# A change to a kernel

A Trainium2 kernel in raw Bass. Each change is traced through the code before it is run; then its result is given, and at the end why.

## The inputs

From the reference program:

~~~python
D_MODEL = 1024
BATCH = 1
SEQ = 1024
DEPTH = 2
CHUNK = 64
HEAD_DIM = 64
A_Q_HEADS = 6
A_KV_HEADS = 2
A_GROUP = A_Q_HEADS // A_KV_HEADS
WINDOW = 128
A_PREV_CHUNKS = WINDOW // CHUNK - 1
A_BAND = (A_PREV_CHUNKS + 1) * CHUNK
B_HEADS = 6
B_QK_DIM = 32
B_V_DIM = 2 * B_QK_DIM
Q_BLOCK = 128
POOL_WINDOWS = (2, 4, 8, 16)
C_GROUPS = len(POOL_WINDOWS)
C_GROUP_DIM = 64
A_WIDTH = A_Q_HEADS * HEAD_DIM
B_WIDTH = B_HEADS * B_V_DIM
C_WIDTH = C_GROUPS * C_GROUP_DIM
MIX_WIDTH = A_WIDTH + B_WIDTH + C_WIDTH
IN_SPLITS = (A_Q_HEADS * HEAD_DIM, A_KV_HEADS * HEAD_DIM, A_KV_HEADS * HEAD_DIM,
             B_HEADS * 2 * B_QK_DIM, B_HEADS * 2 * B_QK_DIM, B_WIDTH, C_WIDTH)
IN_WIDTH = sum(IN_SPLITS)
IN_OFFSETS = tuple(int(v) for v in np.cumsum(IN_SPLITS)[:-1])
N_REL_BUCKETS = 32
REL_MAX_DISTANCE = 128
N_ATTN_HEADS = A_Q_HEADS + B_HEADS
D_FF = 2816
CONV_WIDTH = 3
LN_EPS = 1e-5
SUBLN_EPS = 1e-5
NEG_INF = -1e30
ALPHA = (2 * DEPTH) ** 0.25
def setup_inputs(seed: int = 0) -> dict:
    key = jax.random.key(seed)
    ks = jax.random.split(key, 24)
    f32 = jnp.float32
    nrm = lambda k, shape, sc: jax.random.normal(k, shape, f32) * sc
    return {
        'x': nrm(ks[0], (BATCH, SEQ, D_MODEL), 1.0),
        'w_in': nrm(ks[1], (DEPTH, D_MODEL, IN_WIDTH), D_MODEL ** -0.5),
        'a_sink': nrm(ks[2], (DEPTH, A_Q_HEADS), 0.5),
        'lam_q1': nrm(ks[3], (DEPTH, B_QK_DIM), 0.1),
        'lam_k1': nrm(ks[4], (DEPTH, B_QK_DIM), 0.1),
        'lam_q2': nrm(ks[5], (DEPTH, B_QK_DIM), 0.1),
        'lam_k2': nrm(ks[6], (DEPTH, B_QK_DIM), 0.1),
        'b_subln_g': 1.0 + nrm(ks[7], (DEPTH, B_V_DIM), 0.02),
        'c_pool_w': nrm(ks[8], (DEPTH, C_GROUPS, C_GROUP_DIM, C_GROUP_DIM), C_GROUP_DIM ** -0.5),
        'c_scale': 1.0 + nrm(ks[9], (DEPTH, C_WIDTH), 0.1),
        'w_o': nrm(ks[10], (DEPTH, MIX_WIDTH, D_MODEL), BETA * MIX_WIDTH ** -0.5),
        'ln1_g': 1.0 + nrm(ks[11], (DEPTH, D_MODEL), 0.02),
        'ln1_b': nrm(ks[12], (DEPTH, D_MODEL), 0.02),
        'w_up': nrm(ks[13], (DEPTH, D_MODEL, 2 * D_FF), D_MODEL ** -0.5),
        'conv_w': nrm(ks[14], (DEPTH, CONV_WIDTH, 2 * D_FF), CONV_WIDTH ** -0.5),
        'conv_b': nrm(ks[15], (DEPTH, 2 * D_FF), 0.02),
        'w_down': nrm(ks[16], (DEPTH, D_FF, D_MODEL), BETA * D_FF ** -0.5),
        'ln2_g': 1.0 + nrm(ks[17], (DEPTH, D_MODEL), 0.02),
        'ln2_b': nrm(ks[18], (DEPTH, D_MODEL), 0.02),
        'rel_bias': nrm(ks[19], (N_REL_BUCKETS, N_ATTN_HEADS), 0.5),
    }
def setup_inputs(seed=0):
    import zlib
    import numpy as np
    out = dict(_drawn_inputs(seed))
    spreads = {}
    factors = {'a_sink': 8.0,
     'lam_q1': 8.0,
     'lam_k1': 3.223,
     'lam_q2': 3.785,
     'lam_k2': 3.257,
     'b_subln_g': 8.0,
     'conv_b': 6.463}
    for name, (base, spread) in spreads.items():
        noise = np.random.default_rng([zlib.crc32(name.encode()), seed]).standard_normal(out[name].shape)
        drawn = base * np.exp(spread * noise) if base else spread * noise
        out[name] = jnp.asarray(drawn.astype(out[name].dtype))
    for name, factor in factors.items():
        out[name] = (out[name] * factor).astype(out[name].dtype)
    return out
~~~

## The kernel

This version passes the check below. Parts that the changes do not touch are left out, as marked.

~~~python
import math
from contextlib import ExitStack
import numpy as np
import concourse.bass as bass
from concourse import mybir
F32 = mybir.dt.float32
F32R = mybir.dt.float32r
I32 = mybir.dt.int32
ALU = mybir.AluOpType
ACT = mybir.ActivationFunctionType
AX = mybir.AxisListType
P = 128
DEPTH, S, D = 2, 1024, 1024
KT = D // P
HALF = 512
HT = HALF // P
HD = 64
A_HEADS, B_HEADS, QK = 6, 6, 32
PAIRS = 3
A_W, KV_W, B_W, C_W = 384, 128, 384, 256
COL_AQ, COL_AK, COL_AV = 0, A_W, A_W + KV_W
COL_BQ = A_W + 2 * KV_W
COL_BK, COL_BV = COL_BQ + B_W, COL_BQ + 2 * B_W
COL_C = COL_BQ + 3 * B_W
D_FF = 2816
FT = D_FF // P
GROUPS = FT // 2
POOL_WINDOWS = (2, 4, 8, 16)
PADC = 16
NEAR = 256
REL = 384
BUCKETS, MAX_DISTANCE = 32, 128
ALPHA = (2 * DEPTH) ** 0.25
SCALE_A, SCALE_B = HD ** -0.5, QK ** -0.5
EPS = 1e-5
MASKED = -1e30
LAM_INIT = [0.8 - 0.6 * math.exp(-0.3 * l) for l in range(DEPTH)]
SLOTS = 4
UNITS = 48
PARTS = 4
TAP = [0, 44, 128]
LN_G, LN_B = [88, 104], [96, 112]
CONV_B, C_SCALE, SUB_G = 172, 216, 218
SINK, NEG_SINK, NEG_LAM = 224, 230, 236
NPRM = 256
STACKED = ((0, 0, 1), (0, 1, 0))
def unit_of(u):
    head, n = divmod(u, 2 * HT)
    kind, t = ("b", n) if n < HT else ("a", n - HT)
    return kind, head if kind == "b" else head // 2 + PAIRS * (head % 2), t
def head_of_b(u):
    return u // (2 * HT)
def project(l, h):
    def p(*names):
        out = []
        for n in names:
            if (l, h) == (0, 1):
                out += [("Pp", l, h, n, part) for part in range(PARTS - 1)]
            out.append(("P", l, h, n))
        return out
    values = [("V", l, h, i) for i in range(HT)]
    def c(*steps):
        return [("CW", l, h, *step) for step in steps]
    def r(i):
        return [("LR", l - 1, h, 1, i)] if l > 0 else []
# ... lines 66 to 84 left out
def mixing(l, h):
    return [("MR", l, h)] + [("M", l, h, i) for i in range(HT + 1)] + [("O", l, h, c, q) for c in range(2) for q in range(HT)]
def norm(l, h, w):
    out = [("LM", l, h, w)]
    if (l, w) == (DEPTH - 1, 1):
        return out + [("LF", l, h, i) for i in range(HT)]
    out += [("LZ", l, h, w, i) for i in range(HT)]
    return out + [("LO", l, h, w, j) for j in range(KT // 2)] + [("LE", l, h, w)]
def feed_forward(l, h):
    downs = [("D", l, h, g, d) for g in range(GROUPS) for d in range(KT)]
    out = [("H", l)] * h
    for n in range(2 * FT):
        out += [("U", l, h, n // 2, n % 2, part) for part in range(PARTS)]
        if n < HT:
            out.append(("LR", l, h, 0, n))
        if n >= 6:
            out += downs[2 * (n - 6):2 * (n - 5)]
    return out + [("UE", l, h)] + downs[2 * (2 * FT - 6):]
def share(e):
    kind = e[0]
# ... lines 105 to 108 left out
        wide = width_of(h, min(u, UNITS - 1))[1] / HALF
# ... lines 110 to 112 left out
    if kind in ("A1", "AT", "AW"):
# ... lines 114 to 123 left out
def length(e):
    return {"U": 4 / PARTS, "P": 4 / PARTS, "V": 4 / PARTS, "Pp": 4 / PARTS, "D": 1.0}.get(e[0], 0.0)
def merge(main, other, until=1.0):
    out, n, had = [], 0, 0.0
    each = until * sum(map(length, main)) / sum(map(share, other))
    due = 0.0
    for e in main:
        while n < len(other) and due + share(other[n]) * each <= had + 1e-9:
            due += share(other[n]) * each
            out.append(other[n])
            n += 1
        out.append(e)
        had += length(e)
    return out + other[n:]
def stages():
    first = project(0, 0)
    bias = [("R", n) for n in range(12)]
# ... lines 141 to 158 left out
def width_of(h, u):
    kind, head, t = unit_of(u)
    last = h * HT + t
    lo = 0 if kind == "b" else max(0, last - 1)
    return lo, (last + 1 - lo) * P
def unseen(h, u):
    kind, head, t = unit_of(u)
    return HD if kind == "a" and h * HT + t > 0 else 0
def two_step(e):
    return e[2] == 1 and unit_of(e[3])[0] == "b"
def ring_of(e):
    kind = e[0]
    if kind == "U":
        return f"d{BANK[e[:5]]}"
    if kind in ("R", "D", "AV") or (kind in ("P", "W") and e[1] == 0):
        return f"d{BANK[e]}"
    if kind in ("P", "W"):
        order = ("c0", "bq0", "bk0", 0, "c1", "bq1", "bk1", "bq2", 1, "bk2", "ak")
        if e[3] in order:
            return ("sb", "tb")[order.index(e[3]) % 2]
        return "tb" if e[3] == "aq2" else "sb"
    if kind == "X":
        return ("sb", "tb")[e[2] % 2]
    if kind in ("A1", "A2"):
        return "sb"
    if kind == "AT":
        return "tb"
    if kind == "M":
        return ("sb", "tb")[e[3] % 2]
    return ("sb", "tb")[e[4] % 2]
def last_of_head(e):
    kind, l, h, u = e
    if kind == "A1" and two_step(e):
        return None
    head, n = divmod(u, 2 * HT)
    if n == HT - 1 and head + 1 < B_HEADS:
        return "stacks", head + 1
    if n == 2 * HT - 1 and head % 2 == 1 and head + 1 < B_HEADS:
        return "table", (head + 1) // 2
    return None
def gains_load(e):
    return e[0] == "D" and e[1] < DEPTH - 1 and e[3:] == (GROUPS - 1, 0)
def signals(e):
    kind = e[0]
    if kind in ("R", "D", "AV"):
        r = ring_of(e)
        out = {r + "_full": 1, r + "_free": 1}
        if gains_load(e):
            out["gb_in"] = 32
        return out
# ... lines 209 to 247 left out
    if kind in ("A1", "A2"):
# ... lines 249 to 262 left out
        return {"onorm": HT}
    if kind == "M":
        i = e[3]
        if i == HT:
            return {ring_of(("M", 0, 0, i - 1)) + "_free": 1, "m_hi": 1, "mixed": 1, "gb_in": 32}
        out = {ring_of(e) + "_full": 1, "m_hi": 1}
        if i >= 1:
            out[ring_of(("M", 0, 0, i - 1)) + "_free"] = 1
        return out
    if kind == "LZ":
        return {"zn": 1}
    if kind == "LO":
        r = ring_of(e)
        out = {r + "_full": 1, r + "_free": 1, "xh": 1}
        if e[4] >= 1:
            out["xl"] = 1
        return out
    if kind == "LE":
        return {"xl": 1}
    if kind == "LF":
        return {"out_ready": 1, "stored": 16}
    if kind == "U":
        f, v, part = e[3:]
        if part < PARTS - 1:
            return {}
        out = {ring_of(e) + "_full": 1, ring_of(e) + "_free": 1, "tap0": 1}
        if v == 1:
            out["gate"] = 1
# ... lines 291 to 298 left out
EVENTS = stages()
AT = {e: n for n, e in enumerate(EVENTS)}
assert len(AT) == len(EVENTS)
def place_banks():
    bank, read = {}, [-1] * 4
    for e in EVENTS:
        kind, keys = e[0], []
        if kind in ("R", "D", "AV") or (kind in ("P", "W") and e[1] == 0 and e not in bank):
# ... lines 307 to 325 left out
BANK = place_banks()
def full(e):
    return ring_of(e) + "_full"
def free(e):
    return ring_of(e) + "_free"
def totals():
    out, now = [], {}
    for e in EVENTS:
        for name, by in signals(e).items():
            now[name] = now.get(name, 0) + by
        out.append(dict(now))
    return out
TOTALS = totals()
def after(e, name):
    return TOTALS[AT[e]].get(name, 0)
def before(e, name):
    return TOTALS[AT[e] - 1].get(name, 0) if AT[e] else 0
def normed(l, h):
    return ("LE", l - 1, h, 1)
def tiles_of(e):
    if e[0] == "Pp":
        return [("P",) + e[1:4]] if e[4] == 0 else []
    if e[0] == "P" and e[1:3] == (0, 1):
        return []
    if e[0] in ("P", "V", "O") or (e[0] == "U" and e[5] == 0):
        return [e]
    if e[0] == "D" and e[4] % 4 == 0:
        return [e]
    return []
def ends(tile):
    kind = tile[0]
# ... lines 357 to 370 left out
    return tile, ring_of(tile) + "_full"
def place_tiles():
    tiles = [t for e in EVENTS for t in tiles_of(e)]
    slots, held = {}, [None] * SLOTS
    former = {}
    for t in tiles:
        n = min(range(SLOTS), key=lambda n: -1 if held[n] is None else AT[ends(held[n])[0]])
        slots[t], former[t], held[n] = n, held[n], t
    return tiles, slots, former
TILES, SLOT, FORMER = place_tiles()
NUMBER = {t: n for n, t in enumerate(TILES)}
def dmas(tile):
    return 2 if tile[0] == "V" or (tile[0] == "P" and tile[3][:2] == "aq") else 1
class Count:
    def __init__(self, sem, n=0):
        self.sem, self.n = sem, n
    def up(self, by=1):
        self.n += by
        return self.n
def inverse_root(eng, h, tmp, dst, done):
    y, t = tmp
    guess = 0x5F3759DF - 0.5 * (2.0 ** 31 + 2.0 ** 23)
    done(eng.tensor_scalar(y.bitcast(I32), h.bitcast(I32), -0.5, guess, ALU.mult, ALU.add))
    for n in range(3):
        done(eng.tensor_tensor(t, y, y, ALU.mult))
        done(eng.tensor_tensor(t, t, h, ALU.mult))
        done(eng.scalar_tensor_tensor(dst if n == 2 else y, t, 1.5, y, ALU.add, ALU.mult))
def encoder(nc, x, w_in, a_sink, lam_q1, lam_k1, lam_q2, lam_k2, b_subln_g, c_pool_w, c_scale, w_o,
            ln1_g, ln1_b, w_up, conv_w, conv_b, w_down, ln2_g, ln2_b, rel_bias,
            onehot, mask_a, mask_b, pool_ratio, identity, out, rep_dram, near_dram, prm_dram):
    with ExitStack() as ctx:
# ... lines 402 to 404 left out
        def sb(name, cols, dt=F32):
            total[0] += cols * 4
            return nc.alloc_sbuf_tensor_at(name, [P, cols], dt, offset=base + total[0] - cols * 4)
        def over(name, at, cols, dt=F32):
            return nc.alloc_sbuf_tensor_at(name, [P, cols], dt, offset=base + at)
        x_hi, x_lo, x_res, mid, hi_at, mid_at = {}, {}, {}, {}, {}, {}
# ... lines 411 to 433 left out
        pool_tail = sb("pool_tail", 2 * PADC)[:, :].rearrange("p (c t) -> p c t", c=2)
        conv_tail = sb("conv_tail", 2 * 2 * FT)[:, :].rearrange("p (c t) -> p c t", t=2)
        tail_part = sb("tail_part", 48)[:, 0:2 * FT]
        far = sb("far", 8)[:, :]
        ust = sb("ust", 128)[:, :].rearrange("p (n c) -> p n c", n=8)
        rst = sb("rst", 4 * HT * B_HEADS)[:, :].rearrange("p (n c) -> p n c", n=4)
        bn = sb("bn", 2 * HT * 12)[:, :].rearrange("p (h n c) -> p h n c", h=2, n=HT)
        mv = sb("mv", 8)[:, :].rearrange("p (n c) -> p n c", n=4)
        lst = sb("lst", 24)[:, :].rearrange("p (n c) -> p n c", c=4)
        stage_qk, o_tok, pooled, c_mix, hid, normal, gains, x_in = {}, {}, {}, {}, {}, {}, {}, {}
        for h in (0, 1):
            stage_qk[h] = over(f"stage_qk{h}", mid_at[h], 2048, F32R)[:, :]\
                .rearrange("p (n v s) -> p n v s", n=2, v=2)
            o_tok[h] = mid[h][:, 0:3072].rearrange("p (t c) -> p t c", t=HT)
            pooled[h] = mid[h][:, 2048:3072].rearrange("p (c s) -> p c s", c=2)
            c_mix[h] = mid[h][:, 3072:4096].rearrange("p (c s) -> p c s", c=2)
            hid[h] = over(f"hid{h}", mid_at[h], 4096, F32R)[:, :]\
                .rearrange("p (g j v s) -> p g j v s", g=2, j=2, v=2)
            normal[h] = mid[h][:, 0:2048].rearrange("p (j n s) -> p j n s", j=2, n=2)
# ... lines 453 to 477 left out
        qk_dram = nc.dram_tensor("qk_scratch", (2, PAIRS, 2, P, S), F32, kind="Internal").ap()
        near_rows = near_dram.rearrange("a b c p n -> (a b c) p n")
        pt = ctx.enter_context(nc.psum_tensor("psum", [P, 8 * HALF], F32))
        ps = pt[:, :]
        bank_of = {"sb": 4, "tb": 6}
        def d_bank(n):
            return ps[:, n * HALF:(n + 1) * HALF]
        def wide(ring):
            return ps[:, bank_of[ring] * HALF:(bank_of[ring] + 2) * HALF]
        def ring_bank(e):
            r = ring_of(e)
            if r[0] == "d":
                return d_bank(int(r[1]))
            if e[0] == "P" and e[3] == "aq1":
                return wide(r)[:, HALF:]
            return wide(r)[:, 0:HALF]
        s = {n: ctx.enter_context(nc.semaphore(n)) for n in (
            *(f"d{n}_{what}" for n in range(4) for what in ("full", "free")), "sb_full", "sb_free", "tb_full", "tb_free", "v_used",
            "o_used", "gb_in", "res_in", "xl", "xh", "pooled", "part_hi", "parts_outFalse", "parts_outTrue", "stacked", "tb_landed",
            "ta_landed", "a_ready", "probs", "weights", "onorm", "m_hi", "mixed", "zn",
            "out_ready", "stored", "tap0", "history", "gate", "prod", "hid_high", "hid_low",
            "w_ready", "w_high", "dve_done", "ident_in", "small", "ratio_in", "stage_in", "pool_zero", "pool_w_in",
            "rep_ready", "rep_stored", "near_landed", "near_masked", "near_stored",
            "lam_sum", "lam_exp", "prm_made", "ends_in")}
        landed = [ctx.enter_context(nc.semaphore(f"landed{n}")) for n in range(SLOTS)]
        x_landed = [ctx.enter_context(nc.semaphore(f"x_landed{n}")) for n in range(S // P)]
        def prm(l, c, n=1):
            return prm_all[:, l, c:c + n]
        def e_of(h, u, m, width):
            at = (u % 4 * 2 + m) * HALF if h == 0 else (u % 3 if m == 0 else 3) * S
            return e_buf[h][:, at:at + width]
        def bias_table(l, h, u, width):
            kind, head, t = unit_of(u)
            if kind == "b":
                return table_b[h][:, S - width:]
            return table_a[h][:, head // PAIRS, NEAR - width:]
        def keys_of_a(e, copy):
            for a in range(2):
                rows = slice(HD * a, HD * (a + 1))
                if e[2] == 0:
                    copy(k_a[rows, a, 0:P], ring_bank(e)[rows, HALF - P:])
                i = copy(k_a[rows, a, P:], ring_bank(e)[rows, :])
            return i
# ... lines 521 to 528 left out
        def _(sp):
# ... lines 530 to 568 left out
            def fill_free(e):
                while filled[0] < len(TILES):
                    former = FORMER[TILES[filled[0]]]
                    if former is not None and (e is None or AT[ends(former)[0]] > AT[e]):
                        break
                    fill(filled[0])
                    filled[0] += 1
# ... lines 576 to 588 left out
            def residual_in(h):
                for t in range(HT):
                    sp.dma_start(x_res[h][:, t, :], x_rows[HT * h + t]).then_inc(s["res_in"], 16)
            def gains_in(l, h, w):
                for n, v in enumerate(((ln1_g, ln1_b), (ln2_g, ln2_b))[w]):
                    sp.dma_start(gains[h][:, n:n + 1, :], v[l:l + 1].partition_broadcast(P)).then_inc(s["gb_in"], 16)
            for e in EVENTS:
# ... lines 596 to 601 left out
                elif e[0] == "M" and e[3] == HT:
                    sp.wait_ge(s["mixed"], after(e, "mixed"))
                    gains_in(e[1], e[2], 0)
                elif gains_load(e):
# ... lines 606 to 608 left out
                if e[0] == "P" and e[3][0] == "b":
                    l, h, what = e[1], e[2], e[3]
                    ring = ring_of(e)
                    name = "parts_out" + str(what[1] == "k")
                    sp.wait_ge(s[ring + "_free"], after(e, ring + "_free"))
                    for v in range(2):
                        sp.dma_start(qk_dram[int(what[1] == "k"), int(what[2]), v, :, h * HALF:(h + 1) * HALF],
# ... lines 616 to 628 left out
                elif e[0] == "LF":
                    h, i = e[2], e[3]
                    sp.wait_ge(s["out_ready"], after(e, "out_ready"))
                    sp.dma_start(out_rows[HT * h + i], x_res[h][:, i, :]).then_inc(s["stored"], 16)
            sp.wait_ge(s["stored"], 16 * 2 * HT)
        @block.gpsimd
        def _(pool):
            arrived = [Count(landed[n]) for n in range(SLOTS)]
            for n, tile in enumerate(TILES):
                slot = SLOT[tile]
                pool.wait_ge(landed[slot], arrived[slot].up(16 * dmas(tile)))
                cuts = [slice(c, c + 256) for c in range(0, 1024, 256)]
                for q, cut in enumerate(cuts):
                    nc.gpsimd.tensor_copy(w_hi[:, slot, cut], w_raw[:, slot, cut]).then_inc(s["w_high"], 1)
                    pool.wait_ge(s["w_high"], 4 * n + q + 1)
                    i = nc.gpsimd.tensor_tensor(w_lo[:, slot, cut], w_raw[:, slot, cut],
                                                w_hi[:, slot, cut].bitcast(F32), ALU.subtract)
                i.then_inc(s["w_ready"], 1)
        @block.tensor
        def _(pe):
            def tile_in(tile):
                pe.wait_ge(s["w_ready"], NUMBER[tile] + 1)
                return SLOT[tile]
            def take(e, ring=None, more=0):
                ring = ring or ring_of(e)
                uses = before(e, ring + "_full") + more
                if uses > 0:
                    pe.wait_ge(s[ring + "_free"], uses)
            def dense(o, n, h, ks, signal):
                for k in ks:
                    wh, wl = (w[:, n, k * P:(k + 1) * P] for w in (w_hi, w_lo))
                    for w, v in ((wh, x_hi[h]), (wh, x_lo[h]), (wl, x_hi[h])):
                        mm = nc.tensor.matmul(o, w, v[:, k, :], start=(k == 0 and w is wh and v is x_hi[h]),
                                              stop=(k == KT - 1 and w is wl))
                if signal is not None:
                    mm.then_inc(s[signal], 1)
            def normal_in(l, h):
                if l == 0:
                    for i in (HT - 2, HT - 1):
                        pe.wait_ge(s[free(("X", h, i))], after(("X", h, i), free(("X", h, i))))
                else:
                    pe.wait_ge(s["xl"], after(normed(l, h), "xl"))
            def mixed_out(e):
                l, h, c, q = e[1:]
# ... lines 673 to 756 left out
            def weights_turned(e):
                l, h, u = e[1:]
                pe.wait_ge(s["weights"], after(("AW", l, h, u), "weights"))
                take(e)
                for b in range(width_of(h, u)[1] // P):
                    mm = nc.tensor.transpose(wide("tb")[:, b * P:(b + 1) * P],
                                             e_of(h, u, 0, (b + 1) * P)[:, b * P:], ident)
                mm.then_inc(s["tb_full"], 1)
            def sums(e):
                l, h, u = e[1:]
                kind, head, t = unit_of(u)
                lo, width = width_of(h, u)
                at = KV_W + HD * head if kind == "b" else HD * (head // PAIRS)
                pe.wait_ge(s["tb_free"], after(("AT", l, h, u), "tb_free"))
                take(e)
                for b in range(width // P):
                    mm = nc.tensor.matmul(ring_bank(e)[:, 0:HD], turned_w[h][:, b * P:(b + 1) * P],
                                          v_all[:, lo + b, at:at + HD],
                                          start=(b == 0), stop=(b == width // P - 1))
                mm.then_inc(s[full(e)], 1)
            def last_stage(l, h, head):
                u = head * 2 * HT + HT - 1
                return ("A2" if h == 1 else "A1", l, h, u)
# ... lines 780 to 889 left out
        def _(act):
# ... lines 891 to 911 left out
            def load_head(h, head, parts=range(6)):
                p, j = divmod(head, 2)
                for n in parts:
                    v, g = divmod(n, 3)
                    stack, cut = ((q_stack, slice(h * HALF, (h + 1) * HALF)), (k_stack, slice(0, (h + 1) * HALF)))[v]
                    src = qk_dram[v, p, STACKED[v][g], 2 * j * QK:2 * (j + 1) * QK, cut]
                    act.dma_start(stack[QK * g:QK * (g + 1), :, 0:cut.stop - cut.start].bitcast(F32),
                                  src.rearrange("(m r) c -> r m c", m=2)).then_inc(s["stacked"], 16)
            def load_near(h, head):
                act.dma_start(table_b[h][:, S - NEAR:], near_rows[A_HEADS + head]).then_inc(s["tb_landed"], 16)
            def load_table(h, p):
                for a in range(2):
                    act.dma_start(table_a[h][:, a, :], near_rows[p + PAIRS * a]).then_inc(s["ta_landed"], 16)
            def high_part(e, l, h, f):
                g, j = f // 2, f % 2
                act.wait_ge(s["prod"], after(e, "prod"))
                if g >= 2:
                    last = ("D", l, h, g - 2, KT - 1)
                    act.wait_ge(s[full(last)], after(last, full(last)))
                nc.scalar.copy(hid[h][:, g % 2, j, 0, :], conv[:, f % 2, 1, :]).then_inc(s["hid_high"], 1)
# ... lines 932 to 964 left out
            for e in EVENTS:
# ... lines 966 to 981 left out
                elif kind == "X":
                    h, i = e[1:]
                    r, cut = ring_of(e), slice(i * P, (i + 1) * P)
                    if h == 1 and i == 0:
                        act.wait_ge(s["near_stored"], 16)
                    act.wait_ge(s[r + "_full"], after(e, r + "_full"))
                    src = wide(r).rearrange("p (k c) -> p k c", k=KT)
                    nc.scalar.copy(x_hi[h][:, :, cut], src).then_inc(s["xh"], 1)
                    if (h, i) == (0, HT - 1):
                        constants()
                elif kind == "P":
                    l, h, what = e[1:]
                    r = ring_of(e)
                    if what[0] == "b":
                        j = int(what[1] == "k")
                        name = "parts_out" + str(bool(j))
                        if before(e, name):
                            act.wait_ge(s[name], before(e, name))
                        act.wait_ge(s[r + "_full"], after(e, r + "_full"))
                        nc.scalar.copy(stage_qk[h][:, j, 0, :], ring_bank(e)).then_inc(s["part_hi"], 1)
                    elif what == "ak" and l > 0:
                        act.wait_ge(s[r + "_full"], after(e, r + "_full"))
                        i = keys_of_a(e, nc.scalar.copy)
                        i.then_inc(s[r + "_free"], 1)
                elif kind == "V":
                    l, h, i = e[1:]
                    if i == HT - 1:
                        t = HT * h
                        if l > 0:
                            act.wait_ge(s["tb_full"], after(e, "tb_full"))
                            nc.scalar.copy(v_all[:, t + 2:t + 4, :],
                                           wide("tb").rearrange("p (t c) -> p t c", t=2)).then_inc(s["tb_free"], 1)
                elif kind == "AL":
                    l, h = e[1:]
                    aq = ("P", l, h, "aq2")
                    for ring in (ring_of(aq),) if l == 0 else ("sb", "tb"):
                        act.wait_ge(s[ring + "_free"], after(aq, ring + "_free"))
                    if l == 0 and h == 0:
                        act.wait_ge(s["near_stored"], 16)
# ... lines 1021 to 1029 left out
                elif kind == "M":
                    l, h, i = e[1:]
                    if i < HT:
                        r, cut = ring_of(e), slice(i * P, (i + 1) * P)
                        act.wait_ge(s[r + "_full"], after(e, r + "_full"))
                        src = wide(r)[:, 0:6 * P].rearrange("p (k c) -> p k c", k=6)
                        nc.scalar.copy(x_hi[h][:, 0:3, cut], src[:, 0:3, :])
                        nc.scalar.activation(x_hi[h][:, 3:6, cut], src[:, 3:6, :], ACT.Copy,
                                             scale=prm(l, SUB_G)).then_inc(s["m_hi"], 1)
                    else:
                        nc.scalar.copy(x_hi[h][:, 6:8, :], c_mix[h]).then_inc(s["m_hi"], 1)
                elif kind == "LO":
                    h, j = e[2], e[4]
                    r = ring_of(e)
                    act.wait_ge(s[r + "_free"], after(e, r + "_free"))
                    nc.scalar.copy(x_hi[h][:, 2 * j:2 * j + 2, :], normal[h][:, j % 2, :, :])\
                        .then_inc(s["xh"], 1)
                elif kind == "U":
                    l, h, f, v, part = e[1:]
                    if part < PARTS - 1:
                        continue
                    c = f + v * FT
                    act.wait_ge(s[full(e)], after(e, full(e)))
                    if v == 1 and f >= 2:
                        act.wait_ge(s["hid_low"], before(e, "hid_low"))
                    lead, buf, tap = 0, conv[:, f % 2, v, :], prm(l, c + TAP[2])
                    if h == 0:
# ... lines 1057 to 1063 left out
                    nc.scalar.activation(buf[:, lead:], ring_bank(e)[:, lead:], ACT.Identity,
                                         bias=prm(l, c + CONV_B), scale=tap).then_inc(s["tap0"], 1)
                    if v == 1:
                        gated = ("U", l, h, f, 0, PARTS - 1)
# ... lines 1068 to 1075 left out
        def _(dve):
            done = Count(s["dve_done"])
            def mark(ins):
                ins.then_inc(s["dve_done"], 1)
                return done.up()
            def then(ins):
                dve.wait_ge(s["dve_done"], mark(ins))
            def pool_rows_of(l):
                return (pool_rows[l][:, n, :] for n in range(3))
            def pool_input(e):
                l, h, what = e[1:]
                c, r = int(what[1]), ring_of(e)
                xs, b1, b2 = pool_rows_of(l)
                if before(e, "pooled"):
                    dve.wait_ge(s["pooled"], before(e, "pooled"))
                if h == 0:
                    nc.vector.memset(xs[:, 0:PADC], 0.0)
                else:
                    nc.vector.tensor_copy(xs[:, 0:PADC], pool_tail[:, c, :])
                dve.wait_ge(s[r + "_full"], after(e, r + "_full"))
                nc.vector.tensor_copy(xs[:, PADC:], ring_bank(e)).then_inc(s[r + "_free"], 1)
            def pool_windows(e):
                l, h, c, step = e[1:]
                xs, b1, b2 = pool_rows_of(l)
                past = ("P", l, h, f"c{c}")
                if step == 0:
                    dve.wait_ge(s[free(past)], after(past, free(past)))
                    if h == 0:
                        nc.vector.tensor_copy(pool_tail[:, c, :], xs[:, HALF:])
# ... lines 1105 to 1149 left out
            def stack_stage(l, h, head):
                return ("A2" if h == 1 else "A1", l, h, head * 2 * HT + HT - 1)
            def weights_of(l, h, u):
# ... lines 1153 to 1163 left out
                else:
                    then(nc.vector.tensor_tensor(st[:, 8:9], st[:, 4:5], st[:, 5:6], ALU.add))
                    nc.vector.reciprocal(st[:, 6:7], st[:, 8:9]).then_inc(s["weights"], 1)
            def attention(e):
                kind_e, l, h, u = e
# ... lines 1169 to 1176 left out
                else:
                    o = wide("sb")
                    dve.wait_ge(s["sb_full"], after(e, "sb_full"))
                    if kind_e == "A2":
                        if u >= 1:
                            dve.wait_ge(s["weights"], after(("AW", l, h, u - 1), "weights"))
                        logits_of(e, u, 1, o, True)
                    elif unit_of(u)[0] == "a" or two_step(e):
# ... lines 1185 to 1188 left out
            def roots(l, h):
# ... lines 1190 to 1197 left out
                for i in range(HT):
                    one = o[:, i, :].rearrange("p (n c) -> p n c", n=B_HEADS)
                    by = inv[:, i * B_HEADS:(i + 1) * B_HEADS]
                    nc.vector.tensor_tensor(one, one, by[:, :, None].to_broadcast([P, B_HEADS, HD]), ALU.mult)\
                        .then_inc(s["onorm"], 1)
            def mix(e):
                l, h, i = e[1:]
                if i >= 1:
                    past = ("M", l, h, i - 1)
                    r, cut = ring_of(past), slice((i - 1) * P, i * P)
                    src = wide(r)[:, 0:6 * P].rearrange("p (k c) -> p k c", k=6)
                    dve.wait_ge(s["m_hi"], after(past, "m_hi"))
                    nc.vector.tensor_tensor(x_lo[h][:, 0:3, cut], src[:, 0:3, :], x_hi[h][:, 0:3, cut].bitcast(F32),
                                            ALU.subtract)
                    nc.vector.scalar_tensor_tensor(x_lo[h][:, 3:6, cut], src[:, 3:6, :], prm(l, SUB_G),
                                                   x_hi[h][:, 3:6, cut].bitcast(F32), ALU.mult, ALU.subtract)\
                        .then_inc(s[r + "_free"], 1)
                if i == HT:
                    dve.wait_ge(s["m_hi"], after(e, "m_hi"))
                    nc.vector.tensor_tensor(x_lo[h][:, 6:8, :], c_mix[h], x_hi[h][:, 6:8, :].bitcast(F32), ALU.subtract)\
                        .then_inc(s["mixed"], 1)
            counted, gained = {}, {}
            def stats_of(h, t, c):
                counted[h] = mark(nc.vector.bn_stats(bn[:, h, t, 6 * c:6 * c + 6], x_res[h][:, t, c * HALF:(c + 1) * HALF]))
            mu, root, shift = mv[:, :, 0], lst[:, 3, :], lst[:, 4, :]
            def low_part(l, h, w, j):
                dve.wait_ge(s["xh"], after(("LO", l, h, w, j), "xh"))
                two = slice(2 * j, 2 * j + 2)
                nc.vector.tensor_tensor(x_lo[h][:, two, :], normal[h][:, j % 2, :, :], x_hi[h][:, two, :].bitcast(F32),
                                        ALU.subtract).then_inc(s["xl"], 1)
            def taps(e):
                l, h, f, v, part = e[1:]
                c, o, buf = f + v * FT, ring_bank(e), conv[:, f % 2, v, :]
                tap0, tap1 = prm(l, c + TAP[0]), prm(l, c + TAP[1])
                dve.wait_ge(s["tap0"], after(e, "tap0"))
                one = mark(nc.vector.scalar_tensor_tensor(buf[:, 1:], o[:, 0:HALF - 1], tap1, buf[:, 1:],
                                                          ALU.mult, ALU.add))
                dve.wait_ge(s["dve_done"], one)
                nc.vector.scalar_tensor_tensor(buf[:, 2:], o[:, 0:HALF - 2], tap0, buf[:, 2:], ALU.mult, ALU.add)\
                    .then_inc(s[free(e)], 1)
            def history(l):
                dve.wait_ge(s["tap0"], after(("U", l, 0, FT - 1, 1, PARTS - 1), "tap0"))
                first, second = conv_tail[:, :, 0], conv_tail[:, :, 1]
                t0, t1, b = (prm(l, c, 2 * FT) for c in (TAP[0], TAP[1], CONV_B))
                then(nc.vector.tensor_tensor(tail_part, second, t1, ALU.mult))
                nc.vector.tensor_tensor(second, second, t0, ALU.mult)
                then(nc.vector.tensor_tensor(first, first, t0, ALU.mult))
                nc.vector.tensor_tensor(second, second, b, ALU.add)
                then(nc.vector.tensor_tensor(first, first, b, ALU.add))
                nc.vector.tensor_tensor(first, first, tail_part, ALU.add).then_inc(s["history"], 1)
            def product(l, h, f):
                gate = ("U", l, h, f, 1, PARTS - 1)
                dve.wait_ge(s["gate"], after(gate, "gate"))
                dve.wait_ge(s[free(gate)], after(gate, free(gate)))
                nc.vector.tensor_tensor(conv[:, f % 2, 1, :], conv[:, f % 2, 0, :], conv[:, f % 2, 1, :], ALU.mult)\
                    .then_inc(s["prod"], 1)
            def low_hidden(h, f, high):
                dve.wait_ge(s["hid_high"], high)
                nc.vector.tensor_tensor(hid[h][:, (f // 2) % 2, f % 2, 1, :], conv[:, f % 2, 1, :],
                                        hid[h][:, (f // 2) % 2, f % 2, 0, :].bitcast(F32), ALU.subtract)\
                    .then_inc(s["hid_low"], 1)
            def constants():
                dve.wait_ge(s["small"], 16 * 9)
                nc.vector.tensor_copy(bias_rep, rb[:, :, None].to_broadcast([BUCKETS, 12, P])).then_inc(s["rep_ready"], 1)
                pairs = lam_in.rearrange("p l (v a) d -> p l v a d", a=2)
                then(nc.vector.tensor_tensor(lam_prod, pairs[:, :, :, 0, :], pairs[:, :, :, 1, :], ALU.mult))
                nc.vector.tensor_reduce(lam_sums.rearrange("p (l v) -> p l v", l=2), lam_prod, AX.X, ALU.add)\
                    .then_inc(s["lam_sum"], 1)
# ... lines 1266 to 1268 left out
            for e in EVENTS:
# ... lines 1270 to 1316 left out
                elif kind == "P":
# ... lines 1318 to 1331 left out
                    elif what == "aq2" and l == 0:
                        dve.wait_ge(s[full(e)], after(e, full(e)))
                        for n in range(PAIRS):
                            past = ("P", l, h, f"aq{n}")
                            nc.vector.tensor_copy(q_a[h][:, n, :], ring_bank(past)).then_inc(s[free(past)], 1)
                    elif what == "aq2":
                        dve.wait_ge(s["sb_full"], after(e, "sb_full"))
# ... lines 1339 to 1344 left out
                elif kind == "V" and e[3] == HT - 1:
                    l, h = e[1:3]
                    if l == 0:
                        for t in range(HT):
                            n = BANK["V", l, h, t]
                            dve.wait_ge(s[f"d{n}_full"], after(e, f"d{n}_full"))
                            nc.vector.tensor_copy(v_all[:, HT * h + t, :], d_bank(n)).then_inc(s[f"d{n}_free"], 1)
                    else:
                        dve.wait_ge(s["sb_full"], after(e, "sb_full"))
                        nc.vector.tensor_copy(v_all[:, HT * h:HT * h + 2, :],
                                              wide("sb").rearrange("p (n c) -> p n c", n=2)).then_inc(s["sb_free"], 1)
                elif kind == "W":
                    l, h, c = e[1:]
                    r = ring_of(e)
                    dve.wait_ge(s[r + "_full"], after(e, r + "_full"))
                    nc.vector.tensor_scalar(c_mix[h][:, c, :], ring_bank(e), prm(l, C_SCALE + c), None, ALU.mult)\
                        .then_inc(s[r + "_free"], 1)
                elif kind == "AL":
                    zeros[0] = mark(nc.vector.memset(table_b[e[2]][:, 0:S - NEAR], 0.0))
# ... lines 1364 to 1371 left out
                elif kind == "O" and e[4] == HT - 1:
# ... lines 1373 to 1378 left out
                    for t in range(HT):
                        r = ("sb", "tb")[t // 2]
                        dve.wait_ge(s[r + "_full"], after(e, r + "_full"))
                        i = nc.vector.scalar_tensor_tensor(x_res[h][:, t, cols], x_res[h][:, t, cols], ALPHA,
                                                           wide(r)[:, t % 2 * HALF:(t % 2 + 1) * HALF], ALU.mult, ALU.add)
                        if t % 2 == 1:
                            i.then_inc(s[r + "_free"], 1)
                    for t in range(HT):
                        r = ("sb", "tb")[t // 2]
                        dve.wait_ge(s[r + "_free"], after(e, r + "_free"))
                        stats_of(h, t, c)
                elif kind == "LM":
                    l, h, w = e[1:]
                    if (l, h, w) == (DEPTH - 1, 1, 1):
                        dve.wait_ge(s["out_ready"], HT)
                    dve.wait_ge(s["dve_done"], counted[h])
                    for t in range(HT):
                        one = mark(nc.vector.bn_aggr(mv[:, t, :], bn[:, h, t, :]))
                    dve.wait_ge(s["dve_done"], one)
                    then(nc.vector.tensor_scalar(lst[:, 0, :], mv[:, :, 1], EPS, -0.5, ALU.add, ALU.mult))
                    inverse_root(nc.vector, lst[:, 0, :], (lst[:, 1, :], lst[:, 2, :]), root, then)
                    then(nc.vector.scalar_tensor_tensor(shift, mu, -1.0, root, ALU.mult, ALU.mult))
                elif kind == "LZ":
                    h, i = e[2], e[4]
                    nc.vector.tensor_scalar(x_res[h][:, i, :], x_res[h][:, i, :], root[:, i:i + 1], shift[:, i:i + 1],
                                            ALU.mult, ALU.add).then_inc(s["zn"], 1)
                elif kind == "LO":
                    l, h, w, j = e[1:]
                    r = ring_of(e)
                    dve.wait_ge(s[r + "_full"], after(e, r + "_full"))
                    if j >= 2:
                        past = ("LO", l, h, w, j - 1)
                        dve.wait_ge(s["xl"], after(past, "xl"))
                    for n in range(2):
                        k = 2 * j + n
                        i = nc.vector.tensor_scalar(normal[h][:, j % 2, n, :], wide(r)[:, n * HALF:(n + 1) * HALF],
                                                    prm(l, LN_G[w] + k), prm(l, LN_B[w] + k), ALU.mult, ALU.add)
                    i.then_inc(s[r + "_free"], 1)
                    if j >= 1:
                        low_part(l, h, w, j - 1)
                elif kind == "LE":
                    l, h, w = e[1:]
                    low_part(l, h, w, KT // 2 - 1)
                elif kind == "LF":
                    l, h, i = e[1:]
                    if h == 0 and i == 0:
                        dve.wait_ge(s["ends_in"], 32)
                    then(nc.vector.scalar_tensor_tensor(x_res[h][:, i, :], x_res[h][:, i, :], mu[:, i:i + 1], ends_rep[:, 0, :],
                                                        ALU.subtract, ALU.mult))
                    nc.vector.scalar_tensor_tensor(x_res[h][:, i, :], x_res[h][:, i, :], root[:, i:i + 1], ends_rep[:, 1, :],
                                                   ALU.mult, ALU.add).then_inc(s["out_ready"], 1)
                elif kind == "LR":
                    l, h, w, t = e[1:]
                    if t == 0:
                        at = ("M", l, h, HT) if w == 0 else ("D", l, h, GROUPS - 1, 0)
                        dve.wait_ge(s["gb_in"], after(at, "gb_in"))
                    then(nc.vector.tensor_tensor(x_res[h][:, t, :], x_res[h][:, t, :], gains[h][:, 0, :], ALU.mult))
                    gained[h] = mark(nc.vector.tensor_tensor(x_res[h][:, t, :], x_res[h][:, t, :], gains[h][:, 1, :],
                                                             ALU.add))
                elif kind == "U":
                    l, h, f, v, part = e[1:]
                    if part < PARTS - 1:
                        continue
                    taps(e)
# ... lines 1443 to 1481 left out
_INS = ["x", "w_in", "a_sink", "lam_q1", "lam_k1", "lam_q2", "lam_k2", "b_subln_g", "c_pool_w", "c_scale",
        "w_o", "ln1_g", "ln1_b", "w_up", "conv_w", "conv_b", "w_down", "ln2_g", "ln2_b", "rel_bias"]
def kernel(**inputs):
# ... lines 1485 to 1489 left out
    for name in _INS + list(consts):
        a = np.ascontiguousarray(inputs[name] if name in inputs else consts[name])
        arrays[f"in_{name}"] = a
        args.append(nc.dram_tensor(f"in_{name}", a.shape, mybir.dt.from_np(a.dtype), kind="ExternalInput").ap())
    args.append(nc.dram_tensor("out_0", (1, S, D), F32, kind="ExternalOutput").ap())
    args.append(nc.dram_tensor("rep_scratch", (12, P, REL), F32, kind="Internal").ap())
    args.append(nc.dram_tensor("near_scratch", (PAIRS + 1, 2, 2, P, NEAR), F32, kind="Internal").ap())
    args.append(nc.dram_tensor("prm_scratch", (DEPTH, P, NPRM), F32, kind="Internal").ap())
# ... lines 1498 to 1501 left out
~~~

## The check

Each version is built for the chip and then run in the instruction-level simulator with its race detector on. The run must end, and the outputs must be finite and agree with the reference within bounds. A version can fail by a data race, a semaphore race, a deadlock, NaN or inf, wrong values, a read of memory that it has not written, or a refusal by the build. The simulator fills memory that was never written with NaN and refuses most reads of bytes that still belong to an earlier tile.

## Change 1, to the kernel above

~~~diff
--- before.py
+++ after.py
@@ -196,6 +196,8 @@
     if n == 2 * HT - 1 and head % 2 == 1 and head + 1 < B_HEADS:
         return "table", (head + 1) // 2
     return None
+def on_act(e):
+    return e[4] % 2 == 1
 def gains_load(e):
     return e[0] == "D" and e[1] < DEPTH - 1 and e[3:] == (GROUPS - 1, 0)
 def signals(e):
@@ -269,11 +271,13 @@
         if i >= 1:
             out[ring_of(("M", 0, 0, i - 1)) + "_free"] = 1
         return out
+    if kind == "LM":
+        return {"rooted": 1}
     if kind == "LZ":
         return {"zn": 1}
     if kind == "LO":
         r = ring_of(e)
-        out = {r + "_full": 1, r + "_free": 1, "xh": 1}
+        out = {r + "_full": 1, r + "_free": 2, "xh": 1}
         if e[4] >= 1:
             out["xl"] = 1
         return out
@@ -440,6 +444,7 @@
         bn = sb("bn", 2 * HT * 12)[:, :].rearrange("p (h n c) -> p h n c", h=2, n=HT)
         mv = sb("mv", 8)[:, :].rearrange("p (n c) -> p n c", n=4)
         lst = sb("lst", 24)[:, :].rearrange("p (n c) -> p n c", c=4)
+        mu, root, shift = mv[:, :, 0], lst[:, 3, :], lst[:, 4, :]
         stage_qk, o_tok, pooled, c_mix, hid, normal, gains, x_in = {}, {}, {}, {}, {}, {}, {}, {}
         for h in (0, 1):
             stage_qk[h] = over(f"stage_qk{h}", mid_at[h], 2048, F32R)[:, :]\
@@ -494,7 +499,7 @@
         s = {n: ctx.enter_context(nc.semaphore(n)) for n in (
             *(f"d{n}_{what}" for n in range(4) for what in ("full", "free")), "sb_full", "sb_free", "tb_full", "tb_free", "v_used",
             "o_used", "gb_in", "res_in", "xl", "xh", "pooled", "part_hi", "parts_outFalse", "parts_outTrue", "stacked", "tb_landed",
-            "ta_landed", "a_ready", "probs", "weights", "onorm", "m_hi", "mixed", "zn",
+            "ta_landed", "a_ready", "probs", "weights", "onorm", "m_hi", "mixed", "zn", "rooted",
             "out_ready", "stored", "tap0", "history", "gate", "prod", "hid_high", "hid_low",
             "w_ready", "w_high", "dve_done", "ident_in", "small", "ratio_in", "stage_in", "pool_zero", "pool_w_in",
             "rep_ready", "rep_stored", "near_landed", "near_masked", "near_stored",
@@ -649,9 +654,9 @@
             def tile_in(tile):
                 pe.wait_ge(s["w_ready"], NUMBER[tile] + 1)
                 return SLOT[tile]
-            def take(e, ring=None, more=0):
+            def take(e, ring=None):
                 ring = ring or ring_of(e)
-                uses = before(e, ring + "_full") + more
+                uses = before(e, ring + "_free")
                 if uses > 0:
                     pe.wait_ge(s[ring + "_free"], uses)
             def dense(o, n, h, ks, signal):
@@ -1038,12 +1043,21 @@
                                              scale=prm(l, SUB_G)).then_inc(s["m_hi"], 1)
                     else:
                         nc.scalar.copy(x_hi[h][:, 6:8, :], c_mix[h]).then_inc(s["m_hi"], 1)
+                elif kind == "LZ" and on_act(e):
+                    l, h, w, i = e[1:]
+                    made = ("LM", l, h, w)
+                    act.wait_ge(s["rooted"], after(made, "rooted"))
+                    nc.scalar.activation(x_res[h][:, i, :], x_res[h][:, i, :], ACT.Identity, bias=shift[:, i:i + 1],
+                                         scale=root[:, i:i + 1]).then_inc(s["zn"], 1)
                 elif kind == "LO":
-                    h, j = e[2], e[4]
+                    l, h, w, j = e[1:]
                     r = ring_of(e)
-                    act.wait_ge(s[r + "_free"], after(e, r + "_free"))
-                    nc.scalar.copy(x_hi[h][:, 2 * j:2 * j + 2, :], normal[h][:, j % 2, :, :])\
-                        .then_inc(s["xh"], 1)
+                    act.wait_ge(s[r + "_full"], after(e, r + "_full"))
+                    for n in range(2):
+                        k = 2 * j + n
+                        i = nc.scalar.activation(x_hi[h][:, k, :], wide(r)[:, n * HALF:(n + 1) * HALF], ACT.Identity,
+                                                 bias=prm(l, LN_B[w] + k), scale=prm(l, LN_G[w] + k))
+                        i.then_inc(s[(r + "_free", "xh")[n]], 1)
                 elif kind == "U":
                     l, h, f, v, part = e[1:]
                     if part < PARTS - 1:
@@ -1219,7 +1233,6 @@
             counted, gained = {}, {}
             def stats_of(h, t, c):
                 counted[h] = mark(nc.vector.bn_stats(bn[:, h, t, 6 * c:6 * c + 6], x_res[h][:, t, c * HALF:(c + 1) * HALF]))
-            mu, root, shift = mv[:, :, 0], lst[:, 3, :], lst[:, 4, :]
             def low_part(l, h, w, j):
                 dve.wait_ge(s["xh"], after(("LO", l, h, w, j), "xh"))
                 two = slice(2 * j, 2 * j + 2)
@@ -1391,14 +1404,17 @@
                     l, h, w = e[1:]
                     if (l, h, w) == (DEPTH - 1, 1, 1):
                         dve.wait_ge(s["out_ready"], HT)
+                    if before(e, "zn"):
+                        dve.wait_ge(s["zn"], before(e, "zn"))
                     dve.wait_ge(s["dve_done"], counted[h])
                     for t in range(HT):
                         one = mark(nc.vector.bn_aggr(mv[:, t, :], bn[:, h, t, :]))
                     dve.wait_ge(s["dve_done"], one)
                     then(nc.vector.tensor_scalar(lst[:, 0, :], mv[:, :, 1], EPS, -0.5, ALU.add, ALU.mult))
                     inverse_root(nc.vector, lst[:, 0, :], (lst[:, 1, :], lst[:, 2, :]), root, then)
-                    then(nc.vector.scalar_tensor_tensor(shift, mu, -1.0, root, ALU.mult, ALU.mult))
-                elif kind == "LZ":
+                    nc.vector.scalar_tensor_tensor(shift, mu, -1.0, root, ALU.mult, ALU.mult).then_inc(s["rooted"], 1)
+                    dve.wait_ge(s["rooted"], after(e, "rooted"))
+                elif kind == "LZ" and not on_act(e):
                     h, i = e[2], e[4]
                     nc.vector.tensor_scalar(x_res[h][:, i, :], x_res[h][:, i, :], root[:, i:i + 1], shift[:, i:i + 1],
                                             ALU.mult, ALU.add).then_inc(s["zn"], 1)
@@ -1430,6 +1446,8 @@
                 elif kind == "LR":
                     l, h, w, t = e[1:]
                     if t == 0:
+                        made = ("LZ", l, h, w, HT - 1)
+                        dve.wait_ge(s["zn"], after(made, "zn"))
                         at = ("M", l, h, HT) if w == 0 else ("D", l, h, GROUPS - 1, 0)
                         dve.wait_ge(s["gb_in"], after(at, "gb_in"))
                     then(nc.vector.tensor_tensor(x_res[h][:, t, :], x_res[h][:, t, :], gains[h][:, 0, :], ALU.mult))
~~~

### Trace

1. The hunks in order.
 - `on_act(e)` is true for odd `e[4]`, so it picks LZ tiles 1 and 3.
 - `signals` gives each LM event `rooted: 1`, and gives LO `_free: 2` in place of 1.
 - `mu`, `root` and `shift` move out to encoder scope. They are the same views of `mv` and `lst`.
 - A semaphore `rooted` is added.
 - `take` loses `more` and waits for `before(e, ring + "_free")` in place of `before(e, ring + "_full")`.
 - ACT gains LZ for tiles 1 and 3, in place on `x_res`.
 - ACT's LO now reads PSUM `wide(r)` directly and writes `x_hi`. It signals `_free` for n=0 and `xh` for n=1.
 - DVE's LM waits on `zn`, signals `rooted` and waits for it. DVE keeps LZ tiles 0 and 2.
 - DVE's LR waits on `zn` at t=0.

2. The moved views. `mu = mv[:, :, 0]`, `root = lst[:, 3, :]` and `shift = lst[:, 4, :]` are now defined before every engine block. `lst` has 24 columns, six rows of four, so row 4 exists. Each pointer operand is `[P, 1]`. No bytes are added to SBUF.

3. Does ACT read `root` and `shift` after they are made? The last root operation goes through `then`, which waits for its completion. The shift write carries `.then_inc(s["rooted"], 1)`, and ACT has `act.wait_ge(s["rooted"], after(made, "rooted"))`. Only DVE increments `rooted`, once per LM, so value n names LM n. The old `then` around the shift is replaced by `dve.wait_ge(s["rooted"], after(e, "rooted"))`, which protects DVE's own LZ reads.

4. Can the next LM overwrite `lst` while ACT still reads it? The first LM has `before(e, "zn")` = 0 and skips the wait. The second waits for 4, the third for 8. Four increments per norm come from two on each engine, and the full sum needs both of ACT's. That line closes the overwrite, and the in-place `x_res` writes of the earlier norm as well.

5. LR after LZ. DVE at t=0 waits for `zn` after LZ tile 3, which is a full sum again. ACT's writes of tiles 1 and 3 are therefore finished before DVE multiplies `x_res`. On the way in, ACT's LZ follows `rooted`, which follows `counted[h]`, the last `bn_stats` on that half. PE's waits on `zn` are left out. If one asked for an intermediate value, two engines could meet it in either order, but no printed line shows such a wait.

6. `take` with the new total. For M, tile 2 goes back to `sb`. M0 gives `sb_full` 1, and the M1 event books `sb_free` 1, so the old and new sums agree. For LO, j=0 is on `sb` and j=1 on `tb`; j=2 returns to `sb`. With base F of `sb_free` before j=0, the wait for j=2 is F+2. That demands both the DVE increment and the ACT increment of j=0. Parts of the remaining signal table are left out, so the totals of other rings cannot be formed here.

7. What does F+2 prove about ACT? The loop reads
 `wide(r)[:, n * HALF:(n + 1) * HALF]`, with `i.then_inc(s[(r + "_free", "xh")[n]], 1)`.
 For j=0, n=0 reads bank 4 and adds to `sb_free`. Then n=1 reads bank 5 and adds to `xh`, not to `sb_free`. DVE's increment sits on its own second `tensor_scalar`, covering DVE's reads of banks 4 and 5. So `sb_free` can stand at F+2 while ACT's read of bank 5 has not finished, or not begun.

8. Is that late read ordered with PE by another path? DVE waits for `xh` of j=0 only in `low_part(l, h, w, 0)`, called in its LO j=1 after that event's `_free` increment. The `_free` for j=0 was already given. The `xl` from `low_part` would order it if PE waited on that before j=2, but the printed signals name `_free` as the ring's release. PE's LO body is left out. On `take` alone, the transposes of j=2 into bank 5 and ACT's n=1 read of j=0 have no order. The pair j=1 and j=3 has the same gap at bank 7 of `tb`. After j=3 the next reader of `x_hi` in `normal_in` waits for `xl` after LE, and that follows every `xh`.

9. A second question does not need the unseen PE body: how are ACT and DVE ordered on one bank? The old ACT line was `act.wait_ge(s[r + "_free"], after(e, r + "_free"))`, after DVE had left PSUM, and ACT then read SBUF `normal`. The new line is `act.wait_ge(s[r + "_full"], after(e, r + "_full"))`. DVE's first wait for the same event is `dve.wait_ge(s[r + "_full"], after(e, r + "_full"))`. Both are released by the same PE increment.

10. Run j=0 by hand. PE fills banks 4 and 5 over all 128 partitions and raises `sb_full`. ACT starts k=0 on `wide("sb")[:, 0:512]`, bank 4. DVE starts `tensor_scalar` for k=0 on the same 512 columns of bank 4. No semaphore stands between them. Then both take bank 5 for k=1. For j=1 the same happens with banks 6 and 7 unless one engine happens to lag; at j=2 DVE also waits for `xl` of j=1, and that does not hold ACT. The last trip, j=3, repeats it on `tb`.

11. Is read against read harmless? The Trainium skill's PSUM page says that ScalarE and VectorE accessing one bank and 32-partition quadrant at once raises a collision, reads against reads included, and that the colliding readers mostly get wrong data. The neighbouring code respects this. In M, DVE waits for `m_hi` before reading ACT's source bank. In `taps`, DVE waits for `tap0`. In V for l > 0, DVE takes `sb` and ACT takes `tb`. LO is now a place where this separation is missing.

12. Remaining operands. An ACT Identity with `[P, 1]` bias and scale from `prm` is already used in U, and ACT may read PSUM. `x_hi` is rewritten only after `_full`, raised by PE work issued after the matmuls that read the old `x_hi`; matmuls complete in program order. `low_part` still has its `xh` wait, and in-order ACT completion makes `xh` cover n=0 too. The arithmetic is the same affine on both engines, so values would be close apart from collisions.

13. Weighing. The LZ split is closed by `rooted` and the `zn` totals. Two faults remain, both in LO. The first met is ACT and DVE reading bank 4 together at the first LO, with nothing ordering them. Next is `_free` raised on n=0 while n=1 still has bank 5 to read before PE refills it for j=2. Both are data races on PSUM banks. No printed line orders the first pair, while the second depends partly on PE lines left out. The forecast is that the check reports a data race, at a PSUM bank of the LO stage.

Verdict before the run: it fails with a data race (chance of passing: 8 in 100).

### Result

The version failed with a data race.

~~~text
PsumBankConflict: PSUM bank conflict (core 0): Activation READ(psum) and the earlier DVE READ(psum) both use PSUM bank 4, partitions 0-31, and nothing orders them: the earlier instruction is DVE instruction #528 and engine Activation is only synchronized with DVE instructions through #527.
Prior Instruction I-22008 : DVE TensorScalarPtr wait:S[sb_full]>=57 out=[dt.float32@mid0_52_set:[[4096, 128], [1, 512]]] in=[dt.float32@psum_set+2048:[[4096, 128], [1, 512]], dt.float32@prm_all_66_set+88:[[512, 128], [1, 1]], dt.float32@prm_all_66_set+96:[[512, 128], [1, 1]]] op0=AluOpType.mult reverse0=False op1=AluOpType.add reverse1=False apply_transpose=False is_tensor_scalar_addr=False is_scalar_tensor_tensor=False is_tensor_tensor_scan=False negate_second_output=False 
Current Instruction I-18850 : ACT Activation wait:S[sb_full]>=57 out=[dt.float32r@x_hi0_49_set:[[4096, 128], [1, 512]]] in=[dt.float32@psum_set+2048:[[4096, 128], [1, 512]], dt.float32@prm_all_66_set+96:[[512, 128], [1, 1]], dt.float32@prm_all_66_set+88:[[512, 128], [1, 1]], 0] func=ActivationFunctionType.Identity  update:S[sb_free]++1
~~~

## Trying a fix

Steps 9 to 11 found it: DVE #528 and the ACT Activation both wait for `sb_full>=57` and read bank 4; ACT is ordered only through DVE #527. If DVE waits for LO's own `xh` before reading, its `_free` also covers ACT's n=1, closing step 7's gap.

~~~diff
--- before.py
+++ after.py
@@ -1423,4 +1423,5 @@
                     r = ring_of(e)
                     dve.wait_ge(s[r + "_full"], after(e, r + "_full"))
+                    dve.wait_ge(s["xh"], after(e, "xh"))
                     if j >= 2:
                         past = ("LO", l, h, w, j - 1)
~~~

ACT reads both banks first, then DVE reads and gives the second `_free`; PE's F+2 therefore follows every reader. No total changes. ACT's LO needs only PE's `_full`, so the new wait closes no cycle within LO, and `normal` is now used by DVE alone. The remaining risk is unprinted: PE's `zn` waits or a ring whose `_free` total lags under the new `take`, which this stop may have hidden. Chance of passing: 82 in 100.

The patched version failed with a data race.

~~~text
RaceCondition: Single-core race (core 0)
READ(mid0_52) without proper synchronization with prior op WRITE(mid0_52) which is DVE instruction #528, but this READ is only synchronized with DVE instructions through #527.
Prior Instruction I-22009 : DVE TensorScalarPtr wait:S[xh]>=9 out=[dt.float32@mid0_52_set:[[4096, 128], [1, 512]]] in=[dt.float32@psum_set+2048:[[4096, 128], [1, 512]], dt.float32@prm_all_66_set+88:[[512, 128], [1, 1]], dt.float32@prm_all_66_set+96:[[512, 128], [1, 1]]] op0=AluOpType.mult reverse0=False op1=AluOpType.add reverse1=False apply_transpose=False is_tensor_scalar_addr=False is_scalar_tensor_tensor=False is_tensor_tensor_scan=False negate_second_output=False 
[cut]
~~~

### A second try, on top of the first

The first fault is gone: the DVE write now waits for `xh>=9`. Another that it hid now shows, and the first patch alone does not reach it. The message is cut before the reading instruction. Its prior write is DVE #528, `normal` for j=0, n=0, in `mid0`; the reader is ordered only through #527 and is likely the subtraction in `low_part`. There DVE reads `normal` after waiting only for `xh`. In the kernel above, ACT waited for DVE's `_free`, copied `normal`, then raised `xh`, so `xh` proved the write. Change 1 made ACT wait for `_full`, so `xh` proves nothing about DVE's writes of the same LO, and queue order does not make this read safe. `low_part` must wait for the same LO's full `_free` total, which includes the increment on DVE's second write. One wait there serves the calls from both LO and LE.

~~~diff
--- before.py
+++ after.py
@@ -1235,5 +1235,7 @@
                 counted[h] = mark(nc.vector.bn_stats(bn[:, h, t, 6 * c:6 * c + 6], x_res[h][:, t, c * HALF:(c + 1) * HALF]))
             def low_part(l, h, w, j):
-                dve.wait_ge(s["xh"], after(("LO", l, h, w, j), "xh"))
+                past = ("LO", l, h, w, j)
+                dve.wait_ge(s["xh"], after(past, "xh"))
+                dve.wait_ge(s[free(past)], after(past, free(past)))
                 two = slice(2 * j, 2 * j + 2)
                 nc.vector.tensor_tensor(x_lo[h][:, two, :], normal[h][:, j % 2, :, :], x_hi[h][:, two, :].bitcast(F32),
~~~

The awaited total holds ACT's n=0 and DVE's n=1 increment, so both halves of `normal` are written before the subtraction. Both are issued before `low_part`, so nothing waits on its own future. Later increments on that ring follow PE's `take` of this total. `normal` is reused only after `xl`. What remains is the unprinted PE body, its `zn` waits and the other rings' totals under the new `take`. Chance of passing: 82 in 100.

The patched version passed the check.

The pass supports both added waits on the simulator; the first was run alone and failed, the second was not run without the first, and the patched version was not run on a chip. It cures both faults and gives up the two engines' overlap on one LO's banks. The first forecast's "The remaining risk is unprinted" was false: `low_part` was printed. That PE's LO calls `take` is a guess at left-out lines. No further place to mend shows.

## Why change 1 failed

The deciding rule is in the Trainium skill's PSUM page: two engines on one bank and quadrant at once collide, reads against reads included. Before the change, ACT's wait on `_free` let it start only after DVE had left PSUM.

The second fault falls under the rule in the Trainium skill's VectorE page: a Vector instruction that reads what an earlier one wrote needs a semaphore, since the pipeline flush between them does not make the read safe. The page also measured that one intervening Vector instruction removed the stale read. Here DVE writes of the next LO, or the previous `low_part`, stand between write and read, so a chip might not show this fault; the added wait gives the order without leaning on that spacing. Before the change, `xh` carried that order through ACT's copy of `normal`.

A chip would be harmed when the PSUM reads overlap: the page measured error 1004 and mostly wrong data for colliding readers. This kernel on a chip is not run.

The trace in hindsight. Steps 9 to 11 decided the first failure, and the first message confirms them.

Step 12 checked the `xh` wait of `low_part` for `x_hi` and missed `normal`. Step 13's "Two faults remain" was therefore too few: the second run showed a read of DVE's write to `normal` with no order left. Its message is cut before the reader; that the reader is `low_part` is inferred, and the pass with a wait added only there bears it out.

Step 8's fault, `_free` raised on n = 0 before the bank 5 read, leaned on PE lines left out, and no run reported it. In the patched version DVE waits for `xh` before its own reads and `_free`, so the full total covers that read. Step 5's doubt about PE's waits on `zn` also rested on left-out lines; the patched version keeps the split of LZ and passed.

To carry over. When a second engine starts reading a PSUM bank that another already reads, check for a semaphore between the two readers. A shared wait on the producer does not order them, and on trn2 two engines' accesses to one bank and quadrant collide when they overlap in time, two reads included. When a wait moves, check also what it proved further on: a semaphore that once passed through another engine may have been the order between one engine's write and its own later read.
